# A change to a kernel

A Trainium2 kernel in raw Bass. Each change is traced through the code before it is run; then its result is given, and at the end why.

## The inputs

From the reference program:

~~~python
D_MODEL = 1024
BATCH = 1
SEQ = 512
DEPTH = 2
N_A = DEPTH // 2
N_B = DEPTH - N_A
N_VRES = max(N_A - 1, 0)
HEAD_DIM = 64
N_HEADS = D_MODEL // HEAD_DIM
D_FF = 4 * D_MODEL
DECAY_LORA = 64
AAA_LORA = 64
MV_LORA = 32
GATE_LORA = 160
Q_BLOCK = 128
N_MOD = 6
NORM_EPS = 1e-6
GN_EPS = 64e-5
L2_EPS = 1e-12
CTX_LEN = 256
GRID_W = 64
N_MIXERS = 2
EXPAND = 2
D_INNER = EXPAND * D_MODEL
MLSTM_HEADS = 4
MLSTM_HEAD_DIM = D_INNER // MLSTM_HEADS
CHUNK = 64
CONV_K = 3
FOURIER_GROUPS = 8
FOURIER_GROUP_DIM = D_INNER // FOURIER_GROUPS
N_MLSTM_LAYERS = (DEPTH + 1) // 2
N_FOURIER_LAYERS = DEPTH // 2
LAST_MLSTM = ((DEPTH - 1) // N_MIXERS) * N_MIXERS
EPS = 1e-6
H = MLSTM_HEADS
DH = MLSTM_HEAD_DIM
_drawn_inputs = setup_inputs
def setup_inputs(seed=0):
    out = dict(first_inputs(seed))
    for name, value in second_inputs(seed + 1).items():
        if name != "x":
            out[name + "_2"] = value
    return out
def setup_inputs(seed=0):
    import zlib
    import numpy as np
    out = dict(_drawn_inputs(seed))
    spreads = {}
    factors = {'rw_w1': 8.0,
     'rw_w2': 8.0,
     'rw_kk': 3.925,
     'rw_ka': 3.745,
     'rw_lnw': 4.175,
     'rw_lnb': 6.234,
     'kv_norm_g': 8.0,
     'kv_mod_b': 8.0,
     'kv_kg': 8.0,
     'fx_qg': 8.0,
     'm_conv_b_2': 2.97,
     'm_b_i_2': 8.0}
    for name, (base, spread) in spreads.items():
        noise = np.random.default_rng([zlib.crc32(name.encode()), seed]).standard_normal(out[name].shape)
        drawn = base * np.exp(spread * noise) if base else spread * noise
        out[name] = __import__('jax').numpy.asarray(drawn.astype(out[name].dtype))
    for name, factor in factors.items():
        out[name] = (out[name] * factor).astype(out[name].dtype)
    return out
~~~

## The kernel

This version passes the check below. Parts that the changes do not touch are left out, as marked.

~~~python
from contextlib import ExitStack
import numpy as np
import concourse.bass as bass
from concourse import mybir
F32 = mybir.dt.float32
F32R = mybir.dt.float32r
ACT = mybir.ActivationFunctionType
ALU = mybir.AluOpType
AX = mybir.AxisListType
ds = bass.ds
P = 128
T = 512
D = 1024
KT = D // P
TX = 256
TA = TX + T
NF = 4 * D // P
E2 = 2048
ET = E2 // P
CH = 64
NC = T // CH
BLK = 2048
# ... lines 23 to 27 left out
HALF = 0.6065306597126334
# ... lines 29 to 32 left out
def blocks(w, width=256, kt=8):
    w = np.asarray(w)
    rows, n = w.shape
    b = w.reshape(rows // (P * kt), kt, P, n // width, width).transpose(3, 0, 2, 1, 4)
    b = b.reshape(-1, P, kt * width)
    out = np.zeros((b.shape[0], P, BLK), w.dtype)
    out[:, :, :kt * width] = b
    return out
def padded(w, rows, n):
    out = np.zeros((rows, n), np.asarray(w).dtype)
    out[:w.shape[0], :w.shape[1]] = w
    return out
def stream(x):
    def mlp(i):
        up, down = x["mlp_up"][i], x["mlp_down"][i]
# ... lines 48 to 64 stand in the diff
    seq += [("split", f"mlp0_{j}", b) for j, b in enumerate(mlp(0))]
    kv = x["kv_w"]
    wqg = x["fx_wqg"][0]
    seq += [("split", "kvk", blocks(kv[:, :D])),
            ("split", "kvf", blocks(padded(kv[:, 2 * D:], D, P), P)),
            ("split", "kvv", blocks(kv[:, D:2 * D])),
            ("split", "fq", blocks(wqg)),
            ("split", "fo", blocks(x["fx_wo"][0]))]
    seq += [("split", f"mlp1_{j}", b) for j, b in enumerate(mlp(1))]
    w_in = x["m_w_in_2"][0]
    wif = np.asarray(x["m_w_if_2"][0])
    seq.append(("split", "xm0", blocks(w_in[:, :512])))
    for h in range(4):
        c, after = slice(512 * h, 512 * (h + 1)), slice(512 * (h + 1), 512 * (h + 2))
        gate = np.zeros((1, P, 12, P), wif.dtype)
        for t in range(3):
            for d in range(2):
                part = wif[d, t, c].reshape(4, P, 8).transpose(1, 0, 2)
                gate[0, :, 4 * t:4 * t + 4, 64 * d:64 * d + 4] = part[:, :, :4]
                gate[0, :, 4 * t:4 * t + 4, 64 * d + 32:64 * d + 36] = part[:, :, 4:]
        g = np.zeros((1, P, BLK), wif.dtype)
        g[:, :, :12 * P] = gate.reshape(1, P, -1)
        if h < 3:
            seq.append(("split", f"xm{h + 1}", blocks(w_in[:, after])))
        seq += [("split", f"q{h}", blocks(x["m_w_q_2"][0, h], 512, 4)),
                ("split", f"k{h}", blocks(x["m_w_k_2"][0, h], 512, 4)),
                ("raw", f"gate{h}", g)]
    f_in = x["f_w_in_2"][0]
    seq += [("split", "o", blocks(w_in[:, E2:2 * E2])),
            ("split", "z", blocks(w_in[:, 2 * E2:])),
            ("split", "mo", blocks(x["m_w_out_2"][0])),
            ("split", "fu", blocks(f_in[:, :E2])),
            ("split", "fz", blocks(np.asarray(f_in)[:, E2 + folded_channels()])),
            ("split", "fo2", blocks(np.asarray(x["f_w_out_2"][0])[folded_channels()]))]
    return seq
def turned_blocks(w):
    w = np.asarray(w)
    return w.T.reshape(-1, 2, P, D).transpose(0, 2, 1, 3).reshape(-1, P, 2 * D)
def vectors(x):
# ... lines 104 to 112 left out
    v["w0"], v["a0"] = cols(x["rw_w0"][0]), cols(x["rw_a0"][0])
# ... lines 114 to 129 left out
def constants():
# ... lines 131 to 140 left out
    c["keep"] = np.tile(np.arange(T) % CH != 0, (P, 1))
# ... lines 142 to 182 left out
        at = 0
# ... lines 184 to 187 left out
class Dry:
# ... lines 189 to 191 left out
    tensor_copy = tensor_reduce = reciprocal = memset = dma_start = then_inc = wait_ge = nop = _same
    tensor_tensor_scan = affine_select = _same
class Engine:
# ... lines 195 to 209 left out
    def last(self):
        return self.latest, self.book.base.get(self.latest, 0) + self.made[self.latest]
# ... lines 212 to 225 left out
        def at(start, step, i):
            return {s: start.get(s, 0) + (i * step[s] if step[s] else 0) for s in step}
# ... lines 228 to 235 left out
    def inc(self):
        self.made += 1
        return self.handle, 1
# ... lines 239 to 241 left out
    def at(self, n):
        return self.handle, self.base + n
# ... lines 244 to 273 left out
def program(nc, A, out, plan, vat, cat):
    ctx = ExitStack()
    with ctx:
        book = Book(nc, ctx)
        PE, AC, VE, GP, SP = book.engines
        sem = book.sem
        signal = book.flag
# ... lines 281 to 301 left out
        def tiles(name, at, n=None, dt=F32, shape=None):
            shape = shape or [P, n, T]
            words = int(np.prod(shape[1:]))
            assert at * T + words <= NT * T, (name, at, words, NT)
            if name not in named:
                named[name] = nc.alloc_sbuf_tensor_at(name, shape, dt, offset=off0 + at * 2048)
            return named[name]
        ps = ctx.enter_context(nc.psum_tensor("ps", [P, 8, 512], F32))
        def V(name, i=None, n=1):
            at, width = vat[name]
            return vec[:, at:at + width] if i is None else vec[:, at + i:at + i + n]
        def C(name):
            at, width = cat[name]
            return con[:, at:at + width]
        ident, ones, head = C("ident"), C("ones"), C("head")
        raws = [kind for kind, _, n in plan for _ in range(n)]
        seqno, firsts, n_split, n_raw = [], {}, 0, 0
# ... lines 319 to 361 left out
        def split_weights(pool, upto):
            upto = min(upto, n_split)
            while sent["pool"] < upto:
# ... lines 365 to 371 left out
                def one(k, i):
# ... lines 373 to 376 left out
                    pool.tensor_tensor(whi[:, s], wraw[:, f], C("zero").broadcast_to([P, BLK]), ALU.add).then_inc(sem("w_high"), 1)
# ... lines 378 to 397 left out
        acc_ready = sem("acc_ready")
        acc_free = [sem(f"acc_free{b}") for b in range(NACC)]
        turn = {"acc": 0, "banks": NACC}
        def block_of(e, q, i, xhi, xlo, nk, width, tokens=((0, T),), k0=0, first=True, final=True, m0=0, mn=None,
                     open_bank=None, tell=True, bank_free=None, tile_ready=None):
            s = q % SPL
            wh = whi[:, s, :nk * width].rearrange("p (k c) -> p k c", k=nk)
            wl = wlo[:, s, :nk * width].rearrange("p (k c) -> p k c", k=nk)
            e.wait_ge(w_split, q + i + 1)
            told = not tell
            for m in range(width // P if mn is None else mn):
                for a, (t0, nt) in enumerate(tokens):
                    if open_bank is None or first:
                        b = turn["acc"] % turn["banks"]
                        turn["acc"] += 1
                        for w in (bank_free() if bank_free else PE.again(acc_free[b])):
                            e.wait_ge(*w)
                        if open_bank is not None:
                            open_bank[m] = b
                    else:
                        b = open_bank[m]
                    mc = slice((m0 + m) * P, (m0 + m + 1) * P)
                    for k in range(nk):
                        if tile_ready and m == 0 and a == 0:
                            e.wait_ge(*tile_ready(k))
                        passes = ((wh, xhi), (wh, xlo), (wl, xhi))
                        for j, (w, x) in enumerate(passes):
                            o = e.matmul(ps[:, b, :nt], w[:, k, mc], x[:, k0 + k, t0:t0 + nt],
                                         start=first and k == 0 and j == 0,
                                         stop=final and k == nk - 1 and j == 2)
                            if not told:
                                o.then_inc(w_used, 1)
                                told = True
                    if final:
                        o.then_inc(*PE.up(acc_ready))
        def block_by_tile(e, q, xhi, xlo, tile_ready, tokens=((0, T),), bank_free=None):
# ... lines 434 to 497 left out
        def root(e, rooted, at=7):
            e.activation(stat[:, 0], ps[:, at, :4], ACT.Sqrt, bias=C("epsn"), scale=1.0 / D).then_inc(*rooted.inc())
        def inverse_root(e, rooted, inverted):
            e.wait_ge(*rooted.at(1))
            e.reciprocal(stat[:, 1], stat[:, 0]).then_inc(*inverted.inc())
        def spread_root(e, inverted, spread):
# ... lines 504 to 507 left out
            o.then_inc(*spread.inc())
        def norm_of_x(gain, shift, fresh=True):
            rooted, inverted, spread = signal("rooted"), signal("inverted"), signal("root_spread")
# ... lines 511 to 520 left out
            def on_dve(e):
                if fresh:
                    inverse_root(e, rooted, inverted)
                    e.wait_ge(*spread.at(1))
# ... lines 525 to 535 left out
        def gains(e, j, g, scale):
            e.scalar_tensor_tensor(coef[:, j], scale, 1.0, g, ALU.add, ALU.mult).then_inc(*VE.up(sem("dve")))
# ... lines 538 to 540 left out
        with nc.Block() as block:
            squared, summed = signal("x_squared"), signal("square_summed")
            rooted, inverted, spread = signal("rooted"), signal("inverted"), signal("root_spread")
# ... lines 544 to 559 left out
            def _(pool):
                for k, name in enumerate(LAGGED):
# ... lines 562 to 576 left out
            def _(pe):
# ... lines 578 to 580 left out
                spread_root(pe, inverted, spread)
            @block.vector
            def _(dve):
# ... lines 584 to 592 left out
                dve.wait_ge(*VE.last())
                dve.wait_ge(*VE.need(sem("vec_loaded"), 16))
                dve.tensor_tensor(mod[0][:, :16], mod[0][:, :16], V("modb0", 0, 16), ALU.add).then_inc(*VE.up(chain))
        small_sb = tiles("small_sb", 73, shape=[P, T])
        stay, one_ka = small_sb[:, :6 * KT], small_sb[:, 192:192 + KT]
        kk_inv = small_sb[:, 64:192].rearrange("p (a g) -> p a g", g=64)
# ... lines 599 to 612 stand in the diff
            turn["banks"] = 3
            scaled, shifted = signal("x_scaled"), signal("x_shifted")
            own_part, mixed = signal("own_part_made"), signal("mixed")
            mix_high, mix_ready = signal("mix_high"), signal("mix_ready")
            hid_high, hid_ready = signal("hid_high"), signal("hid_ready")
            kk_squared, kk_summed = signal("kk_squared"), signal("kk_summed")
# ... lines 619 to 625 stand in the diff
                return V("pair", 5 * k)
            def read_done(n):
                s = acc_free[n % 3]
                return s, book.base.get(s, 0) + n // 3 + 1
            @block.sync
            def _(sp):
                load_weights(sp, ahead(*rwkv_inputs)[0] - 1)
            @block.gpsimd
            def _(pool):
                split_weights(pool, ahead(*rwkv_inputs)[1] - 1)
            @block.tensor
            def _(pe):
                def full(name, n, width, j, after=lambda i: None):
                    buf, first = mix_to[j], KT * MIX_ORDER.index(j)
                    for i in range(n):
                        if i == 0 and width == 256:
                            block_by_tile(pe, firsts[name][1], buf[0], buf[1], lambda k: [mix_ready.at(first + k + 1)])
                        else:
                            block_of(pe, firsts[name][1] + i, 0, buf[0], buf[1], KT, width,
# ... lines 645 to 650 stand in the diff
                            o = pe.matmul(ps[:, 7, 16 * t + 2 * k:16 * t + 2 * k + 2], ksq[:, k % 2, P * t:P * t + P],
# ... lines 652 to 658 stand in the diff
                            o = pe.matmul(ps[64 * h:64 * h + 64, 3, P * t:P * t + P],
# ... lines 660 to 677 stand in the diff
                    dve.scalar_tensor_tensor(x_sb[:, k], x_sb[:, k], coef[:, 0, k:k + 1], ps[:, 7], ALU.mult,
                                             ALU.mult).then_inc(*scaled.inc())
                def mixing(n):
                    j, k = mixes[n]
                    dve.wait_ge(*own_part.at(n + 1))
                    if n >= 2:
                        dve.wait_ge(*mix_ready.at(n - 1))
                    dve.scalar_tensor_tensor(ps[:, 5 + n % 2], hpad[:, k, :T], V(f"mu{j}", k), ps[:, 3 + n % 2],
                                             ALU.mult, ALU.add).then_inc(*mixed.inc())
                def mix_low(n):
                    j, k = mixes[n]
                    dve.wait_ge(*mix_high.at(n + 1))
                    dve.tensor_tensor(mix_to[j][1][:, k], ps[:, 5 + n % 2], mix_to[j][0][:, k].bitcast(F32),
                                      ALU.subtract).then_inc(*mix_ready.inc())
                def mixing_all(j, done):
                    if done:
                        dve.wait_ge(*VE.need(acc_ready, done))
                    first = KT * MIX_ORDER.index(j)
                    for n in range(first, first + KT):
                        mixing(n)
                        if n > first:
                            mix_low(n - 1)
                    mix_low(first + KT - 1)
                def hidden_low(n, x, lo, hi):
                    dve.wait_ge(*hid_high.at(n + 1))
                    dve.tensor_tensor(lo, x, hi.bitcast(F32), ALU.subtract).then_inc(*hid_ready.inc())
                def stepped(o):
# ... lines 705 to 714 stand in the diff
                    def chunked(z):
                        return z.rearrange("p (c t) -> p c t", t=CH)
                    dve.wait_ge(*kk_spread.at(g + 1))
                    if g:
                        dve.wait_ge(*decayed.at(2 * g))
                    else:
                        dve.wait_ge(*small.at(4))
                    dve.scalar_tensor_tensor(ps[:, 5], kx, kkw(g), ps[:, 3], ALU.mult, ALU.mult).then_inc(*decayed.inc())
                    dve.wait_ge(*gain_made.at(g + 1))
                    dve.tensor_tensor(ps[:, 6], ps[:, 4], kx, ALU.mult).then_inc(*keys_made.inc())
                    dve.wait_ge(*decays.at(2 * (g + 1)))
                    dve.wait_ge(*decayed.at(2 * g + 1))
                    n = stepped(dve.scalar_tensor_tensor(chunked(w_sb[:, g]), chunked(ps[:, 5]), -1.0, before, ALU.mult,
# ... lines 728 to 735 stand in the diff
                    dve.wait_ge(*step.at(m))
                    dve.tensor_tensor(ax, ps[:, 5], en[:, g % 2], ALU.mult).then_inc(*decayed.inc())
                gains(dve, 0, V("nmix0"), mod[0][:, 8:16])
                mu0 = vat["mu0"][0]
                dve.tensor_scalar(stay, vec[:, mu0:mu0 + 6 * KT], -1.0, 1.0, ALU.mult, ALU.add).then_inc(*small.inc())
                dve.tensor_scalar(one_ka, V("pair")[:, 1::5], -1.0, 1.0, ALU.mult, ALU.add).then_inc(*small.inc())
                dve.wait_ge(*VE.last())
                for k in range(3):
                    scale(k)
                for n in range(KT):
                    mixing(n)
                    if n + 3 < KT:
                        scale(n + 3)
# ... lines 749 to 752 left out
                mixing_all(4, 0)
                mixing_all(5, KT)
                for n in range(2):
                    rr = slice(64 * n, 64 * n + 64)
                    hidden_low(n, hid[rr, 0], hidl[rr, 0], hidh[rr, 0])
# ... lines 758 to 776 stand in the diff
                def shift(k):
                    act.wait_ge(*scaled.at(k + 1))
                    act.activation(hpad[:, k, 1:], x_sb[:, k], ACT.Identity, bias=mod[0][:, k:k + 1]).then_inc(*shifted.inc())
                def keep():
                    j, k = mixes[parts_made[0]]
                    if parts_made[0] < KT:
                        act.wait_ge(*shifted.at(k + 1))
                    act.activation(ps[:, 3 + parts_made[0] % 2], hpad[:, k, 1:], ACT.Copy,
                                   scale=stay[:, KT * j + k:KT * j + k + 1]).then_inc(*own_part.inc())
                    parts_made[0] += 1
                def round_mix():
                    n = highs[0]
                    act.wait_ge(*mixed.at(n + 1))
                    act.activation(mix_to[mixes[n][0]][0][:, mixes[n][1]], ps[:, 5 + n % 2], ACT.Copy).then_inc(*mix_high.inc())
                    highs[0] += 1
                def high(n):
                    for _ in range(n):
                        if parts_made[0] < len(mixes):
                            keep()
                        round_mix()
                def read_out(dst, func, bias=0.0, rows=slice(0, P)):
                    b = bank()
                    act.wait_ge(*AC.need(acc_ready))
                    act.activation(dst, ps[rows, b], func, bias=bias).then_inc(*AC.up(acc_free[b]))
                def hidden(x, func, hi, rows=slice(0, P)):
                    read_out(x, func, rows=rows)
                    act.wait_ge(*AC.last())
                    act.activation(hi, x, ACT.Copy).then_inc(*hid_high.inc())
                def hidden_half(n, func):
                    rr = slice(64 * n, 64 * n + 64)
                    hidden(hid[rr, 0], func, hidh[rr, 0], rr)
                def decays_of(g):
                    if g:
                        act.wait_ge(*keys_made.at(g))
                    act.activation(ps[:, 4], a_sb[:, g], ACT.Identity, bias=one_ka[:, g:g + 1],
                                   scale=V("pair", 5 * g + 1)).then_inc(*gain_made.inc())
# ... lines 813 to 824 stand in the diff
                    if k:
                        keep()
                    if k >= 2:
                        round_mix()
                high(2)
                for k in range(KT):
                    high(2)
                    read_out(r_sb[:, k], ACT.Copy)
                high(4)
                hidden_half(0, ACT.Tanh)
                high(4)
                hidden_half(1, ACT.Copy)
                high(KT)
                act.wait_ge(*hid_ready.at(2))
# ... lines 839 to 844 stand in the diff
                    act.wait_ge(*AC.last())
# ... lines 846 to 862 stand in the diff
        tt = annex[:, 8:10].rearrange("p a (s t) -> p (a s) t", t=32)
        tn = annex[:, 10:12].rearrange("p a (s t) -> p (a s) t", t=32)
        tmp = annex[:, 12]
        t11 = [annex[:, 13:15].rearrange("p a t -> p (a t)"), arena[:, 69:71].rearrange("p a t -> p (a t)")]
        d_blk, d_inv, d_turn = (nc.dram_tensor(n, (2, P, 1024), F32, kind="Internal").ap()
                                for n in ("d_blk", "d_inv", "d_turn"))
        d_vb = nc.dram_tensor("d_vb", (P, KT, T), F32, kind="Internal").ap()
        def plane(first, second):
            return lambda p: first + p if p < 4 else second + p - 4
# ... lines 872 to 910 left out
        for i, (name, reader) in enumerate(order):
# ... lines 912 to 914 left out
        before = {name: order[i - 7][0] for i, (name, _) in enumerate(order) if i >= 7}
        phase_start()
        with nc.Block() as block:
# ... lines 918 to 972 left out
            def _(pool):
                def stepped(o):
                    o.then_inc(*inverse_step.inc())
                    pool.wait_ge(*inverse_step.at(inverse_step.made))
                for hf in HALVES:
                    pool.wait_ge(*blk_in.at(16 * (hf + 1)))
                    for s in range(1, 31):
                        n = 31 - s
                        part = tmp[:, :s * n].rearrange("p (i j) -> p i j", j=n)
# ... lines 982 to 990 left out
            def _(pe):
# ... lines 992 to 1074 left out
                def corrected(p):
                    begin(("FG", p, 0), ("FG", p, 1), after=(("T12", p // 2),))
                    step = AT_t(p) - AV_t(p)
# ... lines 1078 to 1086 left out
                def transfer(p):
                    begin(("EP", p, 0), ("EP", p, 1), after=(("FG", p, 0), ("FG", p, 1)))
                    step = BT_t(p) - RB_t(p)
# ... lines 1090 to 1194 left out
            def _(act):
# ... lines 1196 to 1198 left out
                def copied(unit, dst):
                    act.activation(dst, source(unit), ACT.Copy).then_inc(*by_act.inc())
# ... lines 1201 to 1210 left out
                def back(d):
                    for u in (2 * d, 2 * d + 1):
                        copied(("AV", u), arena[:, AV_t(u)])
                    for name, to in (("GKV", GK_t), ("YV", YV_t)):
                        for c2 in range(2):
                            src = source((name, d, c2)).rearrange("p (a c t) -> p a c t", a=2, t=CH)
                            act.activation(by_chunk(to(2 * d), c2), src, ACT.Copy).then_inc(*by_act.inc())
# ... lines 1218 to 1234 left out
                def y_squares(hf):
# ... lines 1236 to 1243 left out
                    act.activation(of_half(yinv[:, 0]), of_half(ps[:, 7, 64:128]), ACT.Sqrt, bias=C("epsg"),
                                   scale=1.0 / 64).then_inc(*y_rooted.inc())
# ... lines 1246 to 1257 left out
            def _(dve):
                def stepped(o):
                    o.then_inc(*own_step.inc())
                    dve.wait_ge(*own_step.at(own_step.made))
# ... lines 1262 to 1277 left out
                def front(p):
                    step = RB_t(p) - A_t(p)
# ... lines 1280 to 1290 left out
                def transfer(p):
                    for c2 in range(2):
                        src = source(("EP", p, c2)).rearrange("p (c a t) -> p c a t", a=2, t=CH)
                        rx = by_chunk(49 + p, c2, 1)[:, 0]
                        dve.tensor_tensor(rx, src[:, :, 0], rx, ALU.add).then_inc(*own_step.inc())
# ... lines 1296 to 1327 left out
                def y_inverse(hf):
# ... lines 1329 to 1331 left out
                    dve.reciprocal(of_half(yinv[:, 1]), of_half(yinv[:, 0])).then_inc(*y_inverted.inc())
# ... lines 1333 to 1371 left out
        def linear(e, name, xhi, xlo, part=(0, None), nk=8, width=256, **kw):
# ... lines 1373 to 1414 left out
        with nc.Block() as block:
# ... lines 1416 to 1440 left out
            def _(act):
# ... lines 1442 to 1444 left out
                for k in range(KT):
                    act.wait_ge(*AC.need(acc_free[k % NACC]))
                    act.activation(hh[:, k], yg[:, k % 2], ACT.Copy).then_inc(*AC.up(sem("rounded")))
# ... lines 1448 to 1452 left out
            def _(dve):
# ... lines 1454 to 1463 left out
                for k in range(KT + 1):
                    if k < KT:
                        b = bank()
                        if k >= 2:
                            dve.wait_ge(*VE.last())
                        dve.wait_ge(*VE.need(acc_ready))
                        dve.tensor_tensor(yg[:, k % 2], ps[:, b], r_sb[:, k], ALU.mult).then_inc(*VE.up(acc_free[b]))
# ... lines 1471 to 1478 left out
                dve.scalar_tensor_tensor(gate, gate, 1.0, V("modb0", 16, 8), ALU.add, ALU.add).then_inc(*VE.up(chain))
                dve.wait_ge(*VE.last())
                dve.wait_ge(*VE.need(sem("x_again"), 16))
                for m in range(KT):
# ... lines 1483 to 1489 left out
                    if m == 4:
                        dve.wait_ge(*cond_used.at(12))
                        dve.tensor_tensor(mod[0][:, 24:40], mod[0][:, 24:40], V("modb0", 24, 16), ALU.add).then_inc(*VE.up(chain))
                        dve.wait_ge(*VE.last())
# ... lines 1494 to 1507 left out
        def mlp_phase(layer, gain_no, context=False):
# ... lines 1509 to 1511 left out
            with nc.Block() as block:
# ... lines 1513 to 1544 left out
                def cond_ends(dve):
# ... lines 1546 to 1551 left out
                    dve.wait_ge(*VE.last())
# ... lines 1553 to 1561 left out
                def context_squares(act):
# ... lines 1563 to 1567 left out
                    act.activation(cstat[:, 0], ps[:, 6, :2], ACT.Sqrt, bias=C("epsn"), scale=1.0 / D).then_inc(*c_rooted.inc())
# ... lines 1569 to 1607 left out
                def _(act):
                    def up_tile(n):
# ... lines 1610 to 1617 left out
                        act.activation(midh[n // KT % 2][:, n % KT], rsq[:, n % 4], ACT.Copy).then_inc(*mid_high.inc())
# ... lines 1619 to 1648 left out
                def _(dve):
# ... lines 1650 to 1661 left out
                    for at, (what, q) in enumerate(order):
                        if at == len(order) - 1:
                            if context:
                                dve.wait_ge(*c_rooted.at(1))
                                dve.reciprocal(cstat[:, 1], cstat[:, 0]).then_inc(*c_inverted.inc())
# ... lines 1667 to 1670 left out
                        if layer == 0 and at == 2:
# ... lines 1672 to 1675 left out
                            dve.wait_ge(*VE.last())
# ... lines 1677 to 1690 left out
        with nc.Block() as block:
# ... lines 1692 to 1710 left out
            def _(act):
                norm_act(act)
                for k in range(KT):
                    b = bank()
                    act.wait_ge(*AC.need(acc_ready))
                    act.activation(kk_sb[:, k], ps[:, b], ACT.Copy).then_inc(*AC.up(acc_free[b]))
                b = bank()
                act.wait_ge(*AC.need(acc_ready))
                act.activation(f16[:, 0], ps[:16, b], ACT.Identity, bias=V("fb")[:16]).then_inc(*AC.up(acc_free[b]))
                act.wait_ge(*AC.last())
                act.activation(f16[:, 1], f16[:, 0], ACT.Abs).then_inc(*AC.up(sem("f_z")))
                act.wait_ge(*AC.last())
                act.activation(f16[:, 1], f16[:, 1], ACT.Exp, scale=-1.0).then_inc(*AC.up(sem("f_z")))
                act.wait_ge(*AC.last())
                act.activation(f16[:, 1], f16[:, 1], ACT.Ln, bias=1.0).then_inc(*AC.up(sem("f_z")))
            @block.vector
            def _(dve):
# ... lines 1728 to 1733 left out
                dve.wait_ge(*VE.last())
                dve.tensor_tensor(f16[:, 2], f16[:, 2], f16[:, 1], ALU.subtract).then_inc(*VE.up(chain))
                dve.wait_ge(*VE.last())
                dve.tensor_tensor_scan(f16[:, 0], f16[:, 3], f16[:, 2], 0.0, ALU.mult, ALU.add).then_inc(*VE.up(chain))
                dve.wait_ge(*VE.last())
# ... lines 1739 to 1784 left out
        with nc.Block() as block:
# ... lines 1786 to 1802 left out
            def _(act):
                def root_of(j):
                    act.wait_ge(*summed.at(KT * (j + 1)))
                    act.activation(lengths[:, j], ps[:16, 5 + j], ACT.Sqrt, bias=C("epsn")[:16],
                                   scale=1.0 / 64).then_inc(*rooted.inc())
                def high_of(j):
                    act.wait_ge(*inverted.at(j + 1))
                    act.activation(rms_split[:16, j], lengths[:, j], ACT.Copy).then_inc(*root_high.inc())
# ... lines 1811 to 1814 left out
                act.activation(pick_r[:], C("pick"), ACT.Copy).then_inc(*picked.inc())
# ... lines 1816 to 1818 left out
                act.activation(f_split[:16, 0], fneg[:], ACT.Copy).then_inc(*f_high.inc())
# ... lines 1820 to 1828 left out
            def _(dve):
# ... lines 1830 to 1832 left out
                def inverse_of(j):
                    dve.wait_ge(*rooted.at(j + 1))
                    dve.reciprocal(lengths[:, j], lengths[:, j]).then_inc(*inverted.inc())
# ... lines 1836 to 1855 left out
        with nc.Block() as block:
# ... lines 1857 to 1859 left out
            inverse, spread = signal("sum_inverse"), signal("sum_spread")
# ... lines 1861 to 1864 left out
            def _(pe):
                def scale(i):
# ... lines 1867 to 1902 left out
                def spread_sums(i):
# ... lines 1904 to 1910 left out
                    o.then_inc(*spread.inc())
# ... lines 1912 to 1927 left out
            def _(act):
# ... lines 1929 to 1938 left out
                def copy(n):
# ... lines 1940 to 1943 left out
                    act.activation(ptr[g % 2][:, 0:t + 1, P * t:P * t + P],
                                   ps[:, 3 + n % 2, :P * (t + 1)].rearrange("p (s t) -> p s t", t=P),
                                   ACT.Copy).then_inc(*copied.inc())
                def round_of(i):
                    act.wait_ge(*weighted.at(i + 1))
                    act.activation(oh[:, i], otile[:], ACT.Copy).then_inc(*rounded.inc())
# ... lines 1950 to 1959 left out
            def _(dve):
# ... lines 1961 to 1970 left out
                def inverse_of(i):
                    dve.wait_ge(*raised.at(8 * i + 8))
                    if i >= 2:
                        dve.wait_ge(*spread.at(i - 1))
                    dve.reciprocal(sums[:, i % 2 + 2], sums[:, i % 2]).then_inc(*inverse.inc())
# ... lines 1976 to 1980 left out
                def weigh(i):
                    dve.wait_ge(*spread.at(i + 1))
                    dve.wait_ge(*gated.at(i + 1))
                    dve.tensor_tensor(otile[:], otile[:], ps[:, 6], ALU.mult).then_inc(*weighted.inc())
                def part(i):
                    dve.wait_ge(*rounded.at(i + 1))
                    dve.tensor_tensor(ol[:, i], otile[:], oh[:, i].bitcast(F32), ALU.subtract).then_inc(*parted.inc())
# ... lines 1988 to 2054 left out
        with nc.Block() as block:
# ... lines 2056 to 2059 left out
            rooted, inverted, spread = signal("rooted"), signal("inverted"), signal("root_spread")
# ... lines 2061 to 2135 left out
            def _(act):
                def read_out(dst, n, **kw):
                    b = bank()
                    act.wait_ge(*AC.need(acc_ready))
                    act.activation(dst, ps[:, b, :n], ACT.Copy, **kw).then_inc(*AC.up(acc_taken))
# ... lines 2141 to 2143 left out
                def silu(h, m):
                    act.wait_ge(*AC.need(sem("conv_done")))
                    act.activation(xc[:, m % 2], xc[:, m % 2], ACT.Silu,
                                   bias=V("convb", 4 * h + m)).then_inc(*AC.up(sem("silu")))
                    act.wait_ge(*AC.last())
                    act.dma_start(d_x[h, :, m], xc[:, m % 2, LAT]).then_inc(*AC.up16(sem(f"skip_sent{m % 2}")))
                    act.activation(xch[:, m], xc[:, m % 2], ACT.Copy).then_inc(*AC.up(sem("xc_high")))
                def round_h(n):
                    src, gain, norm, shift, k, part, width = h_of(n)
                    act.wait_ge(*scaled.at(n + 1))
                    act.activation(h2h[:, k, part], ps[:, 4 + n % 2, :width], ACT.Identity, bias=shift).then_inc(*rounded.inc())
# ... lines 2155 to 2193 left out
            def _(dve):
                def scale_h(n):
                    src, gain, norm, shift, k, part, width = h_of(n)
# ... lines 2197 to 2200 left out
                def part_h(n):
                    src, gain, norm, shift, k, part, width = h_of(n)
# ... lines 2203 to 2213 left out
                dve.wait_ge(*spread.at(1))
# ... lines 2215 to 2224 left out
                dve.wait_ge(*VE.last())
                def conv(h, m):
# ... lines 2227 to 2232 left out
                    def add(kh, kw, dst, src, s=chain):
                        dve.wait_ge(*VE.last())
# ... lines 2235 to 2270 left out
        with nc.Block() as block:
# ... lines 2272 to 2280 left out
            def _(dve):
                def step(o, s=None):
# ... lines 2283 to 2328 left out
        with nc.Block() as block:
# ... lines 2330 to 2341 left out
            def _(pe):
                def spread(i, n):
                    if n == 0 and i >= 2:
                        pe.wait_ge(*PE.need(sem("h_dev")))
                    if n >= 2 or (i == 1 and n == 0):
                        pe.wait_ge(*PE.need(sem("spread_taken"), 1 if n else 2))
                    rr = slice(32 * (n // 2), 32 * (n // 2) + 4)
                    one = ident[rr, 32 * (n // 2) + i:32 * (n // 2) + i + 1].broadcast_to([4, P])
                    pe.matmul(ps[:, 6 + n % 2], one, nrow[rr, n % 2], start=True, stop=True).then_inc(*PE.up(sem("spread")))
# ... lines 2351 to 2395 left out
            def _(act):
                def spread_taken(n):
                    act.wait_ge(*AC.need(sem("spread")))
# ... lines 2399 to 2423 left out
                for i in range(HM):
# ... lines 2425 to 2449 left out
                    act.activation(dev[:, 0], ps[:, 7], ACT.Sqrt, bias=C("epsn"),
                                   scale=1.0 / 512).then_inc(*AC.up(sem("h_dev")))
# ... lines 2452 to 2454 left out
            def _(dve):
                def step(o, s=None):
# ... lines 2457 to 2766 left out
        with nc.Block() as block:
            rooted, inverted, spread = signal("rooted"), signal("inverted"), signal("root_spread")
# ... lines 2769 to 2800 left out
~~~

## The check

Each version is built for the chip and then run in the instruction-level simulator with its race detector on. The run must end, and the outputs must be finite and agree with the reference within bounds. A version can fail by a data race, a semaphore race, a deadlock, NaN or inf, wrong values, a read of memory that it has not written, or a refusal by the build. The simulator fills memory that was never written with NaN and refuses most reads of bytes that still belong to an earlier tile.

## Change 1, to the kernel above

~~~diff
--- before.py
+++ after.py
@@ -48,17 +48,17 @@
         u = [blocks(up[:, D * q:D * (q + 1)]) for q in range(4)]
         d = [blocks(down[D * q:D * (q + 1)]) for q in range(4)]
         return [u[0], u[1], d[0], u[2], d[1], u[3], d[2], d[3]]
-    lora_w = np.zeros((1, P, BLK), np.float32)
+    lora_w, lora_a = np.zeros((1, P, BLK), np.float32), np.zeros((1, P, BLK), np.float32)
     lora_w[0, :64, :D] = x["rw_w2"][0]
-    lora_w[0, 64:, D:] = x["rw_a2"][0]
+    lora_a[0, 64:, :D] = x["rw_a2"][0]
     a1 = np.zeros((D, P), np.float32)
     a1[:, 64:] = x["rw_a1"][0]
     seq = [("split", "wr", blocks(x["rw_wr"][0])),
-           ("split", "w1", blocks(padded(x["rw_w1"][0], D, P), P)),
-           ("split", "a1", blocks(a1, P)),
+           ("split", "w1a1", blocks(np.concatenate([padded(x["rw_w1"][0], D, P), a1], 1))),
            ("split", "g1", blocks(padded(x["rw_g1"][0], D, 256))),
+           ("split", "w2", lora_w),
            ("split", "wk", blocks(x["rw_wk"][0])),
-           ("split", "w2a2", lora_w),
+           ("split", "a2", lora_a),
            ("split", "wv", blocks(x["rw_wv"][0])),
            ("split", "g2", blocks(padded(x["rw_g2"][0], 256, D), D, 2)),
            ("split", "wo", blocks(x["rw_wo"][0]))]
@@ -599,14 +599,14 @@
         hid, hidh, hidl = tiles("hid", 0, 1), tiles("hidh", 2, 1, F32R), tiles("hidl", 3, 1, F32R)
         hidg, ksq = tiles("hidg", 0, 2), tiles("ksq", 0, 2)
         sgh, sgl = tiles("sgh", 4, 2, F32R), tiles("sgl", 6, 2, F32R)
-        cum, en = tiles("cum", 8, 2), tiles("en", 13, 2)
+        cum, en = tiles("cum", 65, KT), tiles("en", 13, 2)
         ep = tiles("ep", 10, shape=[P, 2, NC, CH + 1])
         wend = fixed("wend", [P, NC * KT])
         arena = tiles("arena_all", 0, NT)
         w_sb, a_sb, r_sb, k_sb, v_sb = (arena[:, 33 + 8 * j:41 + 8 * j] for j in range(5))
         A_, B_, C_ = ((tiles(f"mixh{n}", at, KT, F32R), tiles(f"mixl{n}", at + 8, KT, F32R))
                       for n, at in (("a", 17), ("b", 33), ("c", 57)))
-        rwkv_inputs = ("wr", "w1", "a1", "g1", "wk", "w2a2", "wv")
+        rwkv_inputs = ("wr", "w1a1", "g1", "w2", "wk", "a2", "wv")
         MIX_ORDER = (0, 1, 4, 5, 2, 3)
         phase_start()
         with nc.Block() as block:
@@ -619,7 +619,7 @@
             kk_rooted, kk_inverted, kk_spread = signal("kk_rooted"), signal("kk_inverted"), signal("kk_spread")
             gain_made, keys_made, scanned = signal("gain_made"), signal("keys_made"), signal("scanned")
             decays, decayed, step = signal("decays_made"), signal("tile_decayed"), signal("own_step")
-            small, r_copied, r_scaled = signal("small_tables"), signal("r_copied"), signal("r_scaled")
+            small = signal("small_tables")
             mixes = [(j, k) for j in MIX_ORDER for k in range(KT)]
             mix_to = dict(zip(MIX_ORDER, (A_, B_, C_, A_, B_, A_)))
             def kkw(k):
@@ -645,6 +645,8 @@
                                      tile_ready=(lambda k: mix_ready.at(first + k + 1)) if i == 0 else None)
                         after(i)
                 def kk_sums(*tiles_):
+                    if tiles_[0]:
+                        pe.wait_ge(*kk_rooted.at(tiles_[0] // 2))
                     for k in tiles_:
                         pe.wait_ge(*kk_squared.at(k + 1))
                         for t in range(4):
@@ -652,7 +654,9 @@
                                           head[:, 0:P:64], start=True, stop=True)
                         o.then_inc(*kk_summed.inc())
                 def spread(g):
-                    pe.wait_ge(*(kk_inverted.at(1) if g == 0 else decayed.at(2 * g - 1)))
+                    pe.wait_ge(*kk_inverted.at(g // 2 + 1))
+                    if g:
+                        pe.wait_ge(*decayed.at(2 * g - 1))
                     for t in range(4):
                         for h in range(2):
                             c = 16 * t + 2 * g + h
@@ -660,18 +664,24 @@
                                           kk_inv[:, 1, c:c + 1].broadcast_to([P, CH]), ident, start=True, stop=True)
                     o.then_inc(*kk_spread.inc())
                 full("wr", 4, 256, 0)
-                full("w1", 1, P, 1)
-                full("a1", 1, P, 4)
+                for n, j in enumerate((1, 4)):
+                    buf, first = mix_to[j], KT * MIX_ORDER.index(j)
+                    block_of(pe, firsts["w1a1"][1], 0, buf[0], buf[1], KT, 256, m0=n, mn=1, tell=n == 0,
+                             tile_ready=lambda k: mix_ready.at(first + k + 1))
                 full("g1", 1, 256, 5)
+                pe.wait_ge(*hid_ready.at(2))
+                block_of(pe, firsts["w2"][1], 0, hidh, hidl, 1, BLK, mn=KT)
                 full("wk", 4, 256, 2, lambda i: kk_sums(2 * i - 2, 2 * i - 1) if i else None)
-                pe.wait_ge(*hid_ready.at(2))
-                for g in range(KT):
-                    block_of(pe, firsts["w2a2"][1], 0, hidh, hidl, 1, BLK, m0=g, mn=1, tell=g == 0)
-                    block_of(pe, firsts["w2a2"][1], 0, hidh, hidl, 1, BLK, m0=8 + g, mn=1, tell=False)
-                    if g == 2:
-                        kk_sums(6, 7)
                 spread(0)
-                full("wv", 4, 256, 3, lambda i: [spread(g) for g in (2 * i + 1, 2 * i + 2) if g < KT])
+                block_of(pe, firsts["a2"][1], 0, hidh, hidl, 1, BLK, mn=KT)
+                kk_sums(6, 7)
+                spread(1)
+                for n in range(KT):
+                    buf, first = mix_to[3], KT * MIX_ORDER.index(3)
+                    block_of(pe, firsts["wv"][1] + n // 2, 0, buf[0], buf[1], KT, 256, m0=n % 2, mn=1, tell=n % 2 == 0,
+                             tile_ready=None if n else lambda k: mix_ready.at(first + k + 1))
+                    if n + 2 < KT:
+                        spread(n + 2)
             @block.vector
             def _(dve):
                 def scale(k):
@@ -705,10 +715,15 @@
                     o.then_inc(*step.inc())
                     return step.made
                 def scan(g):
-                    dve.wait_ge(*read_done(20 + 2 * g))
-                    if g >= 2:
-                        dve.wait_ge(*decays.at(2 * (g - 1)))
-                    dve.tensor_tensor_scan(cum[:, g % 2], C("keep"), w_sb[:, g], 0.0, ALU.mult, ALU.add).then_inc(*scanned.inc())
+                    dve.wait_ge(*read_done(12 + g))
+                    dve.tensor_tensor_scan(cum[:, g], C("keep"), cum[:, g], 0.0, ALU.mult, ALU.add).then_inc(*scanned.inc())
+                def inverse_lengths(j):
+                    def part(x):
+                        return x.rearrange("p (t g) -> p t g", g=16)[:, :, 4 * j:4 * j + 4]
+                    dve.wait_ge(*kk_rooted.at(j + 1))
+                    n = stepped(dve.tensor_scalar(part(kk_inv[:, 0]), part(kk_inv[:, 0]), 1e-12, None, ALU.max))
+                    dve.wait_ge(*step.at(n))
+                    dve.reciprocal(part(kk_inv[:, 1]), part(kk_inv[:, 0])).then_inc(*kk_inverted.inc())
                 def decay(g):
                     kx, ax, rx = k_sb[:, g], a_sb[:, g], r_sb[:, g]
                     before, at = ep[:, g % 2, :, :CH], ep[:, g % 2, :, 1:]
@@ -728,8 +743,7 @@
                                                          ALU.mult))
                     dve.wait_ge(*keys_made.at(g + 1))
                     stepped(dve.tensor_tensor(kx, ps[:, 6], en[:, g % 2], ALU.mult))
-                    dve.wait_ge(*r_copied.at(g + 1))
-                    dve.tensor_tensor(chunked(rx), chunked(ps[:, 7]), at, ALU.mult).then_inc(*r_scaled.inc())
+                    stepped(dve.tensor_tensor(chunked(rx), chunked(rx), at, ALU.mult))
                     dve.wait_ge(*step.at(n))
                     m = stepped(dve.tensor_tensor(ps[:, 5], ps[:, 5], ax, ALU.mult))
                     stepped(dve.tensor_copy(wend[:, NC * g:NC * g + NC], ep[:, g % 2, :, CH]))
@@ -758,19 +772,17 @@
                 mixing_all(2, 1)
                 for n in range(2):
                     hidden_low(2 + n, hidg[:, n], sgl[:, n], sgh[:, n])
+                for g in range(KT):
+                    scan(g)
                 mixing_all(3, 3)
                 for b in range(2):
                     dve.memset(ep[:, b, :, 0:1], 1.0).then_inc(*small.inc())
-                scan(0)
-                scan(1)
-                dve.wait_ge(*kk_rooted.at(1))
-                n = stepped(dve.tensor_scalar(kk_inv[:, 0], kk_inv[:, 0], 1e-12, None, ALU.max))
-                dve.wait_ge(*step.at(n))
-                dve.reciprocal(kk_inv[:, 1], kk_inv[:, 0]).then_inc(*kk_inverted.inc())
+                inverse_lengths(0)
+                inverse_lengths(1)
                 for g in range(KT):
                     decay(g)
-                    if g + 2 < KT:
-                        scan(g + 2)
+                    if g < 2:
+                        inverse_lengths(g + 2)
             @block.scalar
             def _(act):
                 parts_made, highs = [0], [0]
@@ -813,12 +825,9 @@
                     act.wait_ge(*scanned.at(g + 1))
                     if g >= 2:
                         act.wait_ge(*decayed.at(2 * (g - 1)))
-                    if g:
-                        act.wait_ge(*r_scaled.at(g))
-                    act.activation(ps[:, 7], r_sb[:, g], ACT.Copy).then_inc(*r_copied.inc())
-                    c = cum[:, g % 2].rearrange("p (c t) -> p c t", t=CH)
+                    c = cum[:, g].rearrange("p (c t) -> p c t", t=CH)
                     act.activation(ep[:, g % 2, :, 1:], c, ACT.Exp, scale=-HALF).then_inc(*decays.inc())
-                    act.activation(en[:, g % 2], cum[:, g % 2], ACT.Exp, scale=HALF).then_inc(*decays.inc())
+                    act.activation(en[:, g % 2], cum[:, g], ACT.Exp, scale=HALF).then_inc(*decays.inc())
                 act.wait_ge(*small.at(2))
                 for k in range(KT):
                     shift(k)
@@ -839,6 +848,13 @@
                 for n in range(2):
                     hidden(hidg[:, n], ACT.Sigmoid, sgh[:, n])
                 act.wait_ge(*hid_ready.at(4))
+                def root_lengths(j):
+                    def part(x):
+                        return x.rearrange("p (t g) -> p t g", g=16)[:, :, 4 * j:4 * j + 4]
+                    act.wait_ge(*kk_summed.at(2 * j + 2))
+                    act.activation(part(kk_inv[:, 0]), part(ps[:, 7, :64]), ACT.Sqrt).then_inc(*kk_rooted.inc())
+                for g in range(KT):
+                    read_out(cum[:, g], ACT.Sigmoid, V("w0", g))
                 for k in range(KT):
                     high(1)
                     read_out(k_sb[:, k], ACT.Copy)
@@ -846,17 +862,18 @@
                     if k >= 2:
                         act.wait_ge(*kk_summed.at(k - 1))
                     act.activation(ksq[:, k % 2], k_sb[:, k], ACT.Square, scale=kkw(k)).then_inc(*kk_squared.inc())
+                    if k % 2 and k >= 3:
+                        root_lengths(k // 2 - 1)
                 for g in range(KT):
-                    read_out(w_sb[:, g], ACT.Sigmoid, V("w0", g))
                     read_out(a_sb[:, g], ACT.Sigmoid, V("a0", g))
-                    if g == 4:
-                        act.wait_ge(*kk_summed.at(KT))
-                        act.activation(kk_inv[:, 0], ps[:, 7, :64], ACT.Sqrt).then_inc(*kk_rooted.inc())
-                decays_of(0)
+                    if g == 0:
+                        decays_of(0)
+                root_lengths(3)
+                decays_of(1)
                 for g in range(KT):
-                    if g + 1 < KT:
-                        decays_of(g + 1)
                     read_out(v_sb[:, g], ACT.Copy)
+                    if g + 2 < KT:
+                        decays_of(g + 2)
         annex = nc.alloc_sbuf_tensor_at("annex", [P, 16, T], F32, offset=ring_at)
         tb = [arena[:, 16], annex[:, 15]]
         yinv, ysq = tiles("yinv", 73, shape=[P, 2, 64]), tiles("ysq", 17, 2)
~~~

### Trace

1. The diff, hunk by hunk.
 - `stream`: w1 and a1 merge into one 256-wide block; `w2a2` splits into `w2` and `a2`, reordered.
 - Tiles: `cum` goes from arena 8..9 to 65..72; `rwkv_inputs` is renamed.
 - Signals: `r_copied` and `r_scaled` are removed.
 - PE: `kk_sums` waits on `kk_rooted`; `spread` waits on `kk_inverted.at(g // 2 + 1)`; the lora blocks and wv are reordered.
 - DVE: `scan` works in place on `cum`; `inverse_lengths(j)` is new; `rx` is scaled in place; the scans move before `mixing_all(3, 3)`.
 - ACT: `decays_of` loses the copy to PSUM bank 7; `root_lengths(j)` is new; the w sigmoid goes to `cum`; `decays_of(0)` moves to just after the first `a_sb` read-out.

2. Weight order. The stream gives wr, w1a1, g1, w2, wk, a2, wv. PE consumes the same order, as does `rwkv_inputs`. In w1a1 the columns 0..127 are w1 and 128..255 are a1; `m0=n, mn=1` picks them with buffers of mixes 1 and 4. `lora_w` has rows 0..63, `lora_a` rows 64..127, each in columns 0..1023, so `mn=KT` reads m 0..7. `w_used` is raised once per block: `tell=n == 0` and `tell=n % 2 == 0`, on the first matmul, as with every block. Consistent.

3. Do read-outs match the banks? PE makes accumulations 0..7 (wr), 8, 9 (w1, a1), 10, 11 (g1), 12..19 (w2), 20..27 (wk), 28..35 (a2), 36..43 (wv). ACT reads r, two hidden halves, two hidg, cum, k, a, v in that order. `read_done(12 + g)` names exactly the read-out of `cum[:, g]`: for g = 0 bank 0, count 5; for g = 7 read 19, bank 1, count 7. Closed.

4. Space of `cum`, 65..72. It overlaps the low half of C_ (65..72), read only by a1, and `v_sb` (65..72). The first cum write waits for a w2 accumulation, which PE finishes after a1. `v_sb[:, g]` is written by ACT after `decays_of(g)`: decays 0 and 1 precede v0, decays 2 precedes v1, decays 7 precedes v6. The readers of `cum[:, g]` are ACT itself and the scan, which `scanned.at(g + 1)` covers. The strict FIFO of ACT keeps that overwrite behind the reads.

5. Is bank 7 shared by PE and ACT at once, now that roots are taken in four parts? `root_lengths(0)` waits for `kk_summed` 2 and reads columns 16t+0..3. `kk_sums(2, 3)` first waits for `kk_rooted.at(1)`, (4, 5) for 2, (6, 7) for 3. PE writes nothing to bank 7 between its second sum and that wait. The Trainium skill's PSUM page makes even disjoint columns of one bank collide, so this wait is what matters, and it is present for each part. The old copy of r into bank 7 is gone, with its handshake.

6. Could the k loop lock? ACT at k=3 squares tile 3 and then roots part 0, needing sums 0, 1; PE gave these after wk block 1, needing squares 0, 1 only. PE after block 2 waits root 1, then needs squares 2, 3: done by k=3. At k=7 ACT needs `kk_summed.at(6)`, given after block 3; tiles 6 and 7 need banks freed by earlier reads. PE then meets `spread(0)` on `kk_inverted.at(1)`: DVE reaches it after the scans and `mixing_all(3, 3)`, whose rounds ACT makes within the k loop. No cycle.

7. Tail. PE does a2, then `kk_sums(6, 7)` after root 3; ACT reads all a, then `root_lengths(3)` with `kk_summed.at(8)`. DVE runs `inverse_lengths(0)`, (1), `decay(0)`, (2), `decay(1)`, (3), and `decay(1)` needs `spread(1)`, which needs `kk_inverted` 1 and `decayed` 1. For the last trip `spread(7)` needs `kk_inverted` 4 and `decayed` 13. PE follows wv tile 5 with it. No cycle here either.

8. In-place operands on DVE. `inverse_lengths` waits `step.at(n)` between the max and the reciprocal, on the same slices. `chunked(rx)` reads r_sb, written long before by ACT. Bank 4 is written by `decays_of(0)` after `round_mix` saw `mixed` 48, so DVE's reads of the mixing parts there are over.

9. New neighbours on ACT. The lines are now
 `read_out(a_sb[:, g], ACT.Sigmoid, V("a0", g))`
 `if g == 0: decays_of(0)`.
 The read-out ends with `act.activation(dst, ps[rows, b], ...).then_inc(*AC.up(acc_free[b]))`. `decays_of(0)` skips its `keys_made` wait, since `if g:` is false, and its first instruction is `act.activation(ps[:, 4], a_sb[:, g], ACT.Identity, ...)`. It reads `a_sb[:, 0]`, which the instruction directly before it on ACT writes. Does anything order the two?

10. The waits between them: none. The `scanned.at(1)` wait comes after that read and concerns `cum`. The engine is FIFO in start, but the Trainium skill's VectorE page says a same-engine read-after-write needs a semaphore, with a ScalarE accumulator case measured stale. The kernel treats ACT that way itself: `hidden` puts `act.wait_ge(*AC.last())` between `read_out(x, ...)` and the copy of `x`, and a wait on `AC.last()` stands in the k loop near the read-out of `k_sb`.

11. Was the old place ordered? There `decays_of(0)` followed all eight `a_sb` read-outs. A later read-out's `acc_ready` came from a matmul that had waited for `acc_free` of the bank three turns back, so the write of `a_sb[:, 0]` was known complete. In the new place no later `acc_ready` lies between. `decays_of(1)` still has it: a4's accumulation waited for a1's bank. Only g = 0 is exposed.

12. Forecast. Bank 7 and the cum/v overlap are closed by `kk_rooted` and ACT order; no lock was found. The unordered read of `a_sb[:, 0]` in bytes written by the adjacent instruction occurs on every schedule, so the race detector should report it first, before values matter.

Verdict before the run: it fails with a data race (chance of passing: 8 in 100).

### Result

The version failed with a data race.

~~~text
RaceCondition: Single-core race (core 0)
READ(arena_all_234) without proper synchronization with prior op WRITE(arena_all_234) which is Activation instruction #160, but this READ is only synchronized with Activation instructions through #157.
Prior Instruction I-1948 : ACT Activation wait:S[acc_ready]>=29 out=[dt.float32@arena_all_234_set+20992:[[37888, 128], [1, 512]]] in=[dt.float32@ps_set+512:[[4096, 128], [1, 512]], dt.float32@vec_sb_set+248:[[532, 128], [1, 1]], 1, 0] func=ActivationFunctionType.Sigmoid  update:S[acc_free1]++1
Current Instruction I-1949 : ACT Activation out=[dt.float32@ps_set+2048:[[4096, 128], [1, 512]]] in=[dt.float32@arena_all_234_set+20992:[[37888, 128], [1, 512]], dt.float32@small_sb_223_set+192:[[512, 128], [1, 1]], dt.float32@vec_sb_set+257:[[532, 128], [1, 1]], 0] func=ActivationFunctionType.Identity  update:S[first_in6]++1
~~~

## Trying a fix

Steps 9 to 11 found this fault: I-1948 is the `acc_ready>=29` read-out writing `a_sb[:, 0]`, and I-1949 is the first activation of `decays_of(0)`, synchronized only through #157 while the write is #160. Waiting on that read-out's `acc_free1` supplies the missing completion order.

~~~diff
--- before.py
+++ after.py
@@ -868,4 +868,5 @@
                     read_out(a_sb[:, g], ACT.Sigmoid, V("a0", g))
                     if g == 0:
+                        act.wait_ge(*AC.last())
                         decays_of(0)
                 root_lengths(3)
~~~

`AC.last()` names the increment made by the read-out directly before it, so `a_sb[:, 0]` has landed when `decays_of(0)` reads it. That increment needs nothing behind the wait, so no lock arises, and no count changes. `decays_of(1)` is ordered already through accumulation 32 reusing the bank of 29. The remaining risk is a later fault in the `cum` and `v_sb` overlap or the tail handshakes, which this stop may have hidden; those traced clean. Chance of passing: 84 in 100.

The patched version failed with a data race.

~~~text
RaceCondition: Single-core race (core 0)
WRITE(arena_all_234) without proper synchronization with prior op READ(cum_231) which is Activation instruction #174, but this WRITE is only synchronized with Activation instructions through #172.
Prior Instruction I-1974 : ACT Activation out=[dt.float32@en_232_set+512:[[1024, 128], [1, 512]]] in=[dt.float32@cum_231_set+512:[[4096, 128], [1, 512]], 0, 0.6065306597126334, 0] func=ActivationFunctionType.Exp  update:S[decays_made]++1
Current Instruction I-1984 : ACT Activation wait:S[acc_ready]>=38 out=[dt.float32@arena_all_234_set+33792:[[37888, 128], [1, 512]]] in=[dt.float32@ps_set+512:[[4096, 128], [1, 512]], 0, 1, 0] func=ActivationFunctionType.Copy  update:S[acc_free1]++1
~~~

### A second try, on top of the first

The first fault is gone: the run passes `decays_of(0)`, and a second fault that it hid now shows. I-1974 is the `en` activation of `decays_of(1)`, Activation #174, reading `cum[:, 1]`. I-1984 is the read-out at `acc_ready>=38`; its offset 33792 is arena tile 66, `v_sb[:, 1]`, the same bytes as `cum[:, 1]` once the change moved `cum` to 65. ACT order alone was relied on in step 4, and it is synchronized only through #172: accumulation 37 follows `spread(2)`, which follows `decay(1)`'s first product, made before DVE waits for `decays` 4. The same gap threatens later tiles. A repair needs completion of the `decays_of(g)` reads before each `v_sb[:, g]` write; one wait in the v loop serves every tile, and `cum` keeps its place.

~~~diff
--- before.py
+++ after.py
@@ -873,4 +873,5 @@
                 decays_of(1)
                 for g in range(KT):
+                    act.wait_ge(*decays.at(decays.made))
                     read_out(v_sb[:, g], ACT.Copy)
                     if g + 2 < KT:
~~~

At tile g, `decays.made` is 2(g + 2), capped at 16, so it covers both reads of `cum[:, g]`. Only ACT raises that signal, and every counted increment belongs to an earlier ACT instruction, so the wait cannot close a cycle and no later increment can slip ahead of it. `cum` stays within 65..72 and no space changes. What remains is a fault further down the tail, in the strided `kk_inv` parts or in the next phase. Chance of passing: 85 in 100.

The patched version passed the check.

The run confirms that both faults are gone and that the version ends with right values; it was not run on a chip. That `AC.last()` names the read-out's increment rests on the left-out body of `AC.up`; the second run, which got past that read, supports it.

The patch cures the second fault with more order than needed: v0 needed no wait, and for g up to 6 `decays.made` also holds `v_sb[:, g]` for tile g + 1's Exps.

"synchronized only through #172" does not come from `spread(2)`: `decays_of(2)` waits `keys_made.at(g)`, which follows `gain_made` 2, Activation #172.

## Why change 1 failed

The first rule comes from the message: an earlier write by the same engine has to be synchronised before a read, and program order on ACT is not enough. In the passing kernel `decays_of(0)` followed all the `w_sb` and `a_sb` read-outs, whose `acc_ready` waits depended on PE having seen `acc_free` of the bank.

The second run gives the matching rule for overwrites: ACT's read of bytes has to be known complete before ACT overwrites them. Before the change `cum` had its own place in 8..9, so no v read-out touched bytes that an Exp reads.

Harm on a chip is unclear. The Trainium skill's VectorE page measures stale same-engine reads for tails and for a ScalarE accumulator used as scale. The first fault here is a read of a whole tile from its start, and the second is an overwrite after a read.

The trace in hindsight. Steps 9 to 11 decided the first fault. Their claim that only g = 0 is exposed also held: the second run passed the `a_sb[:, 1]` read of `decays_of(1)` with no wait added there.

Step 4 is contradicted by the second run. It closed `v_sb` over `cum` with "The strict FIFO of ACT keeps that overwrite behind the reads", which is issue order only, and the check refused it at v1. Step 12 carried that mistake into the forecast, and so did the first try.

The first failing run had passed the waits of step 6: the `acc_ready` count of 29 that I-1948 waits for comes from a2, which PE starts after `spread(0)`. It stopped short of the tail in step 7; the patched version, with the same order of blocks, ended.

To carry over. When a block that reads a tile is moved directly behind the instruction on the same engine that writes it, check which wait, perhaps an indirect one through bank handshakes, used to prove that write complete, and do the same for overwrites of tiles the engine has just read.
